# A change to a kernel

A Trainium2 kernel in Tile. Each change is traced through the code before it is run; then its result is given, and at the end why.

## The reference

~~~python
import jax, jax.numpy as jnp
from jax import lax
import numpy as np
D_MODEL = 1024
BATCH = 1
SEQ = 1024
DEPTH = 1
POOL_WINDOWS = (2, 4, 8, 16)
POOL_WIDTH = D_MODEL // 2
POOL_GROUP = POOL_WIDTH // len(POOL_WINDOWS)
N_HEADS = 8
QK_NOPE = 64
QK_ROPE = 32
QK_HEAD = QK_NOPE + QK_ROPE
V_HEAD = 64
ATTN_WIDTH = N_HEADS * V_HEAD
Q_LORA = D_MODEL // 4
KV_LORA = D_MODEL // 8
MIX_WIDTH = POOL_WIDTH + ATTN_WIDTH
IN_SPLITS = (POOL_WIDTH, POOL_WIDTH, Q_LORA, KV_LORA, QK_ROPE, ATTN_WIDTH)
IN_WIDTH = sum(IN_SPLITS)
ROPE_THETA = 10000.0
Q_BLOCK = 128
EPS = 1e-6
kernel_name = "hybrid_pool_mla_adaln_encoder_layer"
def rmsnorm(x, g):
    xf = x.astype(jnp.float32)
    r = lax.rsqrt(jnp.mean(xf * xf, axis=-1, keepdims=True) + EPS)
    return (xf * r).astype(x.dtype) * g
def rope_tables(positions):
    inv = ROPE_THETA ** (-jnp.arange(0, QK_ROPE, 2, dtype=jnp.float32) / QK_ROPE)
    ang = positions.astype(jnp.float32)[..., None] * inv
    return jnp.cos(ang)[:, :, None, :], jnp.sin(ang)[:, :, None, :]
def apply_rope(x, cos, sin):
    x1, x2 = jnp.split(x, 2, axis=-1)
    cos = cos.astype(x.dtype)
    sin = sin.astype(x.dtype)
    return jnp.concatenate([x1 * cos - x2 * sin, x2 * cos + x1 * sin], axis=-1)
def multiscale_pool(u, pool_w, pool_scale):
    B, S, P = u.shape
    uf = u.astype(jnp.float32)
    cs = jnp.concatenate([jnp.zeros((B, 1, P), jnp.float32), jnp.cumsum(uf, axis=1)], axis=1)
    t = jnp.arange(S)
    outs = []
    for gi, w in enumerate(POOL_WINDOWS):
        lo = jnp.clip(t - w // 2, 0, S)
        hi = jnp.clip(t + (w - w // 2), 0, S)
        csg = cs[..., gi * POOL_GROUP:(gi + 1) * POOL_GROUP]
        cnt = (hi - lo).astype(jnp.float32)[None, :, None]
        mean = (jnp.take(csg, hi, axis=1) - jnp.take(csg, lo, axis=1)) / cnt
        diff = (mean - uf[..., gi * POOL_GROUP:(gi + 1) * POOL_GROUP]).astype(u.dtype)
        outs.append(jnp.einsum('bsc,cd->bsd', diff, pool_w[gi]))
    return jnp.concatenate(outs, axis=-1) * pool_scale
def latent_attention(q_lat, kv_lat, k_rope_raw, cos, sin, g_q_lat, w_uq, g_kv_lat, w_ukv, g_qnorm, g_knorm):
    B, S, _ = q_lat.shape
    q = jnp.einsum('bsr,rd->bsd', rmsnorm(q_lat, g_q_lat), w_uq).reshape(B, S, N_HEADS, QK_HEAD)
    kv = jnp.einsum('bsr,rd->bsd', rmsnorm(kv_lat, g_kv_lat), w_ukv).reshape(B, S, N_HEADS, QK_NOPE + V_HEAD)
    k_nope, v = kv[..., :QK_NOPE], kv[..., QK_NOPE:]
    k_rope = jnp.broadcast_to(k_rope_raw[:, :, None, :], (B, S, N_HEADS, QK_ROPE))
    k = jnp.concatenate([k_nope, k_rope], axis=-1)
    q = rmsnorm(q, g_qnorm)
    k = rmsnorm(k, g_knorm)
    q = jnp.concatenate([q[..., :QK_NOPE], apply_rope(q[..., QK_NOPE:], cos, sin)], axis=-1)
    k = jnp.concatenate([k[..., :QK_NOPE], apply_rope(k[..., QK_NOPE:], cos, sin)], axis=-1)
    scale = QK_HEAD ** -0.5
    nblk = S // Q_BLOCK
    qb = q.reshape(B, nblk, Q_BLOCK, N_HEADS, QK_HEAD).transpose(1, 0, 2, 3, 4)
    def attend(qblk):
        s = jnp.einsum('bqhd,bkhd->bhqk', qblk, k, preferred_element_type=jnp.float32) * scale
        p = jax.nn.softmax(s, axis=-1)
        return jnp.einsum('bhqk,bkhd->bqhd', p.astype(v.dtype), v)
    o = lax.map(attend, qb)
    return o.transpose(1, 0, 2, 3, 4).reshape(B, S, ATTN_WIDTH)
def setup_inputs(seed: int = 0) -> dict:
    key = jax.random.key(seed)
    ks = jax.random.split(key, 20)
    L, D = DEPTH, D_MODEL
    nrm = lambda k, shape, fan: jax.random.normal(k, shape, jnp.float32) * fan ** -0.5
    gain = lambda k, shape: 1.0 + 0.05 * jax.random.normal(k, shape, jnp.float32)
    return {
        "x": jax.random.normal(ks[0], (BATCH, SEQ, D), jnp.float32),
        "c": jax.random.normal(ks[1], (BATCH, D), jnp.float32),
        "positions": jnp.tile(jnp.arange(SEQ, dtype=jnp.int32)[None, :], (BATCH, 1)),
        "ada_w": nrm(ks[2], (L, D, 3 * D), D) * 0.5,
        "ada_b": 0.02 * jax.random.normal(ks[3], (L, 3 * D), jnp.float32),
        "norm_g": gain(ks[4], (L, D)),
        "w_in": nrm(ks[5], (L, D, IN_WIDTH), D),
        "pool_w": nrm(ks[6], (L, len(POOL_WINDOWS), POOL_GROUP, POOL_GROUP), POOL_GROUP),
        "pool_scale": gain(ks[7], (L, POOL_WIDTH)),
        "g_q_lat": gain(ks[8], (L, Q_LORA)),
        "w_uq": nrm(ks[9], (L, Q_LORA, N_HEADS * QK_HEAD), Q_LORA),
        "g_kv_lat": gain(ks[10], (L, KV_LORA)),
        "w_ukv": nrm(ks[11], (L, KV_LORA, N_HEADS * (QK_NOPE + V_HEAD)), KV_LORA),
        "g_qnorm": gain(ks[12], (L, QK_HEAD)),
        "g_knorm": gain(ks[13], (L, QK_HEAD)),
        "w_out": nrm(ks[14], (L, MIX_WIDTH, D), MIX_WIDTH),
    }
def reference(x, c, positions, ada_w, ada_b, norm_g, w_in, pool_w, pool_scale, g_q_lat, w_uq,
              g_kv_lat, w_ukv, g_qnorm, g_knorm, w_out):
    cos, sin = rope_tables(positions)
    offs = list(np.cumsum(IN_SPLITS)[:-1])
    h = x
    c_act = jax.nn.silu(c)
    for l in range(DEPTH):
        mod = jnp.einsum('bd,de->be', c_act, ada_w[l]) + ada_b[l]
        shift, scale, gate = jnp.split(mod, 3, axis=-1)
        xn = rmsnorm(h, norm_g[l]) * (1.0 + scale[:, None, :]) + shift[:, None, :]
        proj = jnp.einsum('bsd,de->bse', xn, w_in[l])
        u_pool, g_pool, q_lat, kv_lat, k_rope_raw, g_attn = jnp.split(proj, offs, axis=-1)
        y_pool = multiscale_pool(u_pool, pool_w[l], pool_scale[l]) * jax.nn.silu(g_pool)
        y_attn = latent_attention(q_lat, kv_lat, k_rope_raw, cos, sin, g_q_lat[l], w_uq[l],
                                  g_kv_lat[l], w_ukv[l], g_qnorm[l], g_knorm[l]) * jax.nn.silu(g_attn)
        y = jnp.einsum('bsm,md->bsd', jnp.concatenate([y_pool, y_attn], axis=-1), w_out[l])
        h = h + gate[:, None, :] * y
    return h
_drawn_inputs = setup_inputs
def setup_inputs(seed=0):
    import zlib
    import numpy as np
    out = dict(_drawn_inputs(seed))
    spreads = {}
    factors = {'ada_b': 5.407,
     'norm_g': 5.913,
     'pool_scale': 8.0,
     'g_q_lat': 8.0,
     'w_uq': 4.902,
     'g_kv_lat': 8.0,
     'g_qnorm': 8.0,
     'g_knorm': 8.0}
    for name, (base, spread) in spreads.items():
        noise = np.random.default_rng([zlib.crc32(name.encode()), seed]).standard_normal(out[name].shape)
        drawn = base * np.exp(spread * noise) if base else spread * noise
        out[name] = __import__('jax').numpy.asarray(drawn.astype(out[name].dtype))
    for name, factor in factors.items():
        out[name] = (out[name] * factor).astype(out[name].dtype)
    return out
~~~

## The kernel

This version passes the check below. Parts that the changes do not touch are left out, as marked.

~~~python
from contextlib import ExitStack
import concourse.bass as bass
import concourse.tile as tile
from concourse import mybir
from concourse._compat import with_exitstack
from concourse.masks import make_identity
F32 = mybir.dt.float32
F32R = mybir.dt.float32r
F16 = mybir.dt.float16
I32 = mybir.dt.int32
AF = mybir.ActivationFunctionType
ALU = mybir.AluOpType
AX = mybir.AxisListType
PSUM = bass.MemoryType.PSUM
P = 128
S = 1024
D = 1024
NK = 8
H = 8
LAT = 416
HD = 96
HW = 97
VW = 130
EPS = 1e-6
WINDOWS = (2, 4, 8, 16)
MAGIC = 12582912.0
TWO_PI_PARTS = (6.28125, 0.001934051513671875, 1.255422830581665e-06, 2.430839973754928e-10)
INV_2PI = 0.15915494309189535
GC = 384
XH = 6
XS = (0, 1)
YX = (1, 2)
SMK = 0
SQ = 512
TBK = 4
YS = (8, 9, 10, 11, 12, 13)
NF = 6
LAG = 6
RR = (2,)
RSP = (1, 2, 3, 4)
RSL = ()
YT = (4, 5)
AF0 = (1,)
AFL = (2, 6)
ON = 2
GTG = ("xl5", "xh6", "xl6", "xh7")
RT = ("xh4", "xl4", "xh5", "xh1")
LN2 = 0.6931471805599453
SM_AB, SM_NG, SM_GL, SM_PS, SM_INV, SM_EDGE, SM_N = 0, 24, 32, 35, 39, 55, 119
@with_exitstack
def body(ctx, tc, small, cond, xT, ada_sc, ada_sh, ada_gt, w_lat, w_fm, pool_w, w_uq, w_ukv, gains, pos, w_out, out):
    nc = tc.nc
    V, A, G, T, SY = nc.vector, nc.scalar, nc.gpsimd, nc.tensor, nc.sync
    def f32(ap):
        return ap.bitcast(F32)
    cp = ctx.enter_context(tc.tile_pool(name="const", bufs=1))
    wp = ctx.enter_context(tc.tile_pool(name="wring", bufs=2))
    xp = ctx.enter_context(tc.tile_pool(name="xsplit", bufs=1))
    def const(shape, name, dt=F32):
        return cp.tile(shape, dt, tag=name, name=name)
    sm = const([P, SM_N], "small")
    adab_s = sm[:, SM_AB:SM_AB + 24]
    ng_s = sm[:, SM_NG:SM_NG + 8]
    glat_s = sm[:, SM_GL:SM_GL + 3]
    ps_s = sm[:, SM_PS:SM_PS + 4]
    inv_s = sm[:, SM_INV:SM_INV + 16]
    edge_s = sm[:, SM_EDGE:SM_EDGE + 64]
    ident = const([P, P], "ident")
    make_identity(nc, ident)
    identr = const([P, P], "identr", F32R)
    V.tensor_copy(identr, ident)
    ones = const([P, P], "ones")
    V.memset(ones, 1.0)
    ebias = const([P, 1], "ebias")
    V.memset(ebias, 6.0 * LN2)
    ab1 = const([P, NK], "ab1")
    a_col = const([P, NK], "a_col")
    shift = const([P, NK], "shift")
    gate = const([P, NK], "gate")
    rstd = const([P, NK], "rstd")
    rb = const([P, S], "rb")
    bias_fm = const([P, 12], "bias_fm")
    vsc = const([P, 1], "vsc")
    ksc = const([P, 1], "ksc")
    esc = const([P, 1], "esc")
    nesc = const([P, 1], "nesc")
    xh = [xp.tile([P, S], F32R, tag=f"xh{k}", name=f"xh{k}") for k in range(NK)]
    xl = [xp.tile([P, S], F32R, tag=f"xl{k}", name=f"xl{k}") for k in range(NK)]
    def mod_col(dst, w, cb):
        V.scalar_tensor_tensor(w, w, 1.0, cb, ALU.mult, ALU.mult, accum_out=dst)
    def rsqrt0(y, v):
        V.tensor_scalar(y.bitcast(I32), v.bitcast(I32), 1, None, ALU.logical_shift_right)
        V.tensor_scalar(y.bitcast(I32), y.bitcast(I32), -1.0, 1597463007.0, ALU.mult, ALU.add)
    def rsqrt_(tmp, dst, ssq, n, d):
        v, t = tmp[:, 0, :n], tmp[:, 1, :n]
        V.tensor_scalar(v, ssq, 1.0 / d, EPS, ALU.mult, ALU.add)
        rsqrt0(dst, v)
        for _ in range(3):
            V.tensor_tensor(t, dst, dst, ALU.mult)
            V.scalar_tensor_tensor(t, t, -0.5, v, ALU.mult, ALU.mult)
            V.scalar_tensor_tensor(dst, t, 1.5, dst, ALU.add, ALU.mult)
    pre = ctx.enter_context(ExitStack())
    bank = pre.enter_context(tc.tile_pool(name="psB", bufs=7, space=PSUM))
    smallp = pre.enter_context(tc.tile_pool(name="psC", bufs=1, space=PSUM))
    def bk(name):
        return bank.tile([P, 512], F32, tag="b", name=name)
    def sbk(name):
        return smallp.tile([P, 512], F32, tag="sm", name=name)
    fm_ps = {}
    def fm_weights(i):
        raw = wp.tile([P, NK, P], F32, tag="raw", name=f"fraw{i}")
        SY.dma_start(raw, w_fm[i])
        hi = wp.tile([P, NK, P], F32R, tag="whi", name=f"whi{i}")
        lo = wp.tile([P, NK, P], F32R, tag="wlo", name=f"wlo{i}")
        for k in range(NK):
            ak = a_col[:, k:k + 1]
            A.activation(hi[:, k, :], raw[:, k, :], AF.Copy, scale=ak)
            V.scalar_tensor_tensor(lo[:, k, :], raw[:, k, :], ak, f32(hi[:, k, :]), ALU.mult, ALU.subtract)
        return raw, hi, lo
    def fm_bias(i, pb):
        G.tensor_tensor(pb, pb, shift.unsqueeze(2).broadcast_to([P, NK, P]), ALU.mult)
        for n in (4, 2, 1):
            G.tensor_tensor(pb[:, :n], pb[:, :n], pb[:, n:2 * n], ALU.add)
        psb = sbk(f"psb{i}")
        T.matmul(psb[:, 0:1], pb[:, 0, :], ones[:, 0:1], start=True, stop=True)
        V.tensor_copy(bias_fm[:, i:i + 1], psb[:, 0:1])
    def fm_mm(i, hi, lo, k0=0, k1=NK):
        if k0 == 0:
            fm_ps[i] = [bk(f"fps{i}_{n}") for n in range(2)]
        ps = fm_ps[i]
        for k in range(k0, k1):
            for j, (w, x_) in enumerate(((hi, xh), (hi, xl), (lo, xh))):
                for n in range(2):
                    T.matmul(ps[n], w[:, k, :], x_[k][:, n * 512:(n + 1) * 512],
                             start=(k == 0 and j == 0), stop=(k == NK - 1 and j == 2))
        return ps
    fm_w = {}
    def fm_tile(i):
        if i not in fm_w:
            fm_w[i] = fm_weights(i)
        raw, hi, lo = fm_w.pop(i)
        if i + 1 < 12:
            fm_w[i + 1] = fm_weights(i + 1)
        ps = fm_mm(i, hi, lo)
        fm_bias(i, raw)
        return ps
    tab = ctx.enter_context(ExitStack())
    tb = tab.enter_context(tc.tile_pool(name="tab", bufs=1, side="right"))
    TA = tb.tile([P, NK, 32], F32, tag="TA", name="TA")
    TB = tb.tile([P, NK, 32], F32, tag="TB", name="TB")
    krr = tb.tile([P, NK, 32], F32, tag="krr", name="krr")
    rqk = tb.tile([P, 2, NK, H], F32, tag="rqk", name="rqk")
    up = ctx.enter_context(ExitStack())
    mp = up.enter_context(tc.tile_pool(name="mid", bufs=1, side="right"))
    lat = mp.tile([P, NK, LAT], F32, tag="lat", name="lat")
    rlat = mp.tile([P, 2, NK], F32, tag="rlat", name="rlat")
    gn = rb[:, 704:896].rearrange("p (i c) -> p i c", i=2)
    ggk = mp.tile([P, 64], F32, tag="ggk", name="ggk")
    gqr, gkr = gn[:, 0, 64:], gn[:, 1, 64:]
    KA = krr
    KB = mp.tile([P, NK, 32], F32, tag="KB", name="KB")
    pos_i = mp.tile([P, NK], I32, tag="pos_i", name="pos_i")
    posf = mp.tile([P, NK], F32, tag="posf", name="posf")
    wu_tags = ("wuqh", "wuql", "wkvh", "wkvl")
    with ExitStack() as pa:
        ap = pa.enter_context(tc.tile_pool(name="pA", bufs=1))
        cb = ap.tile([P, D], F32, tag="cb", name="cb")
# ... lines 168 to 170 left out
        wlh = [ap.tile([P, LAT], F32R, tag=f"wlh{k}", name=f"wlh{k}") for k in range(NK)]
        wll = [ap.tile([P, LAT], F32R, tag=f"wll{k}", name=f"wll{k}") for k in range(NK)]
        wlr = [ap.tile([P, LAT], F32, tag=f"wlr{k}", name=f"wlr{k}") for k in range(NK)]
        sumsq = ap.tile([P, S], F32, tag="sumsq", name="sumsq")
        a_raw = ap.tile([P, NK], F32, tag="a_raw", name="a_raw")
        sh_raw = ap.tile([P, NK], F32, tag="sh_raw", name="sh_raw")
        NT1 = 7
        lps = [bk(f"lps{t}") for t in range(NT1)]
        def lat_mm(ps, t, k, passes=(0, 1, 2)):
            ts_ = slice(t * P, (t + 1) * P)
            for i in passes:
                l, r = ((xh, wlh), (xh, wll), (xl, wlh))[i]
                T.matmul(ps[:, :LAT], l[k][:, ts_], r[k], start=(k == 0 and i == 0),
                         stop=(k == NK - 1 and i == 2))
        ascs = []
        for k in range(NK):
            pool, tag = (wp, "raw") if k in (0, 1, 6, 7) else (mp, wu_tags[k - 2])
            ascs.append(pool.tile([P, D], F32, tag=tag, name=f"asc{k}"))
        def lat_prep(k):
            xr = ap.tile([P, S], F32, tag="xr", name=f"xr{k}", bufs=3)
# ... lines 191 to 197 left out
            V.tensor_scalar(a_col[:, k:k + 1], a_raw[:, k:k + 1], ab1[:, k:k + 1], ng_s[:, k:k + 1],
                            ALU.add, ALU.mult)
            A.activation(xh[k], xr, AF.Copy)
            G.tensor_tensor(xl[k], xr, f32(xh[k]), ALU.subtract)
            A.activation(wlh[k], wlr[k], AF.Copy, scale=a_col[:, k:k + 1])
            V.scalar_tensor_tensor(wll[k], wlr[k], a_col[:, k:k + 1], f32(wlh[k]), ALU.mult, ALU.subtract)
            return xr
        def lat_sq(k, xr):
            if k == 0:
                A.activation(sumsq, xr, AF.Square)
            else:
                sq = ap.tile([P, S], F32, tag="sq", name=f"sq{k}", bufs=2)
                A.activation(sq, xr, AF.Square)
                for eng, c_ in ((V, slice(0, SQ)), (G, slice(SQ, S))):
                    eng.tensor_tensor(sumsq[:, c_], sumsq[:, c_], sq[:, c_], ALU.add)
        def small_loads():
            SY.dma_start(gn, gains)
            SY.dma_start(pos_i, pos)
        def tables():
            V.tensor_tensor(ggk, gn[:, 0, 0:64], gn[:, 1, 0:64], ALU.mult)
            gm = rb[:, 512:704].rearrange("p (i c) -> p i c", i=3)
            p2 = ap.tile([P, 4], F32, tag="p2", name="p2")
# ... lines 220 to 248 left out
            for ta, tb_, g in ((TA, TB, gqr), (KA, KB, gkr)):
                for hf in range(2):
                    c_ = slice(hf * 16, hf * 16 + 16)
                    gb = g[:, c_].unsqueeze(1).broadcast_to([P, NK, 16])
                    V.tensor_tensor(ta[:, :, c_], cs, gb, ALU.mult)
                    V.tensor_tensor(tb_[:, :, c_], sn, gb, ALU.mult)
        xrs = {0: lat_prep(0)}
        for k in range(NK):
# ... lines 257 to 266 left out
        for t in range(NT1):
            A.activation(lat[:, t, :], lps[t][:, :LAT], AF.Copy)
        fraw0, fhi0, flo0 = fm_weights(0)
        pst = sbk("pst")
        for t in range(NK):
            T.matmul(pst[:, t:t + 1], sumsq[:, t * P:(t + 1) * P], ones[:, 0:1], start=True, stop=True)
        rsqrt_(ap.tile([P, 2, NK], F32, tag="rx", name="rx"), rstd, pst[:, :NK], NK, D)
        lp7 = bk("lps7")
        for k in range(NK):
            lat_mm(lp7, 7, k)
        A.activation(lat[:, 7, :], lp7[:, :LAT], AF.Copy)
        for d in range(NK):
            if d < 4:
                ash = mp.tile([P, D], F32, tag=wu_tags[d], name=f"ash{d}")
            elif d < 7:
                ash = ap.tile([P, D], F32, tag="xr", name=f"ash{d}", bufs=3)
            else:
                ash = ap.tile([P, D], F32, tag="sq", name=f"ash{d}", bufs=2)
# ... lines 285 to 289 left out
        for t in range(NK):
            dg = ap.tile([P, P], F32, tag="dg", name=f"dg{t}", bufs=3)
            V.tensor_scalar(dg, ident, rstd[:, t:t + 1], None, ALU.mult)
            if t % 4 == 0:
                pr = bk(f"pr{t}")
            T.matmul(pr[:, (t % 4) * P:(t % 4 + 1) * P], ones, dg, start=True, stop=True)
            if t % 4 == 3:
                A.activation(rb[:, (t - 3) * P:(t + 1) * P], pr, AF.Copy)
        fm_mm(0, fhi0, flo0, 5, 8)
        fm_w[1] = fm_weights(1)
        lacc = ap.tile([P, LAT], F32, tag="lacc", name="lacc")
        for k in range(NK):
            if k == 0:
                V.tensor_scalar(lacc, wlr[k], shift[:, 0:1], None, ALU.mult)
            else:
                V.scalar_tensor_tensor(lacc, wlr[k], shift[:, k:k + 1], lacc, ALU.mult, ALU.add)
        pbl = sbk("pbl")
        T.matmul(pbl[:, :LAT], ones, lacc, start=True, stop=True)
        lbias = lacc
        A.activation(lbias, pbl[:, :LAT], AF.Copy)
        lssq = const([P, 2, NK], "lssq")
        for t in range(NK):
            V.scalar_tensor_tensor(lat[:, t, :], lat[:, t, :], rstd[:, t:t + 1], lbias, ALU.mult, ALU.add)
            for j, (c0, c1) in enumerate(((0, 256), (256, 384))):
                jk = ap.tile([P, 256], F32, tag="ljk", name=f"ljk{t}{j}", bufs=2)
                A.activation(jk[:, :c1 - c0], lat[:, t, c0:c1], AF.Square, accum_out=lssq[:, j, t:t + 1])
        wuqh = mp.tile([P, 2, 768], F32R, tag="wuqh", name="wuqh")
        wuql = mp.tile([P, 2, 768], F32R, tag="wuql", name="wuql")
        wkvh = mp.tile([P, 1024], F32R, tag="wkvh", name="wkvh")
        wkvl = mp.tile([P, 1024], F32R, tag="wkvl", name="wkvl")
        for k in range(2):
            uqr = ap.tile([P, 768], F32, tag="xr", name=f"uqr{k}", bufs=3)
            SY.dma_start(uqr, w_uq[:, k, :])
            A.activation(wuqh[:, k, :], uqr, AF.Copy, scale=glat_s[:, k:k + 1])
            V.scalar_tensor_tensor(wuql[:, k, :], uqr, glat_s[:, k:k + 1], f32(wuqh[:, k, :]),
                                   ALU.mult, ALU.subtract)
        ukr = ap.tile([P, 1024], F32, tag="xr", name="ukr", bufs=3)
        SY.dma_start(ukr, w_ukv)
        A.activation(wkvh, ukr, AF.Copy, scale=glat_s[:, 2:3])
        V.scalar_tensor_tensor(wkvl, ukr, glat_s[:, 2:3], f32(wkvh), ALU.mult, ALU.subtract)
        rsqrt_(cp.tile([P, 2, NK], F32, tag="rq", name="rq"), rlat[:, 0, :], lssq[:, 0, :], NK, 256)
        rsqrt_(cp.tile([P, 2, NK], F32, tag="rk", name="rk"), rlat[:, 1, :], lssq[:, 1, :], NK, 128)
        sqv = ap.tile([P, 512], F32, tag="sq", name="sqv", bufs=2)
        A.activation(sqv, ukr[:, 512:], AF.Square, scale=glat_s[:, 2:3])
        pv = sbk("pv")
        T.matmul(pv, ones, sqv, start=True, stop=True)
        vmx = const([P, 1], "vmx")
        V.tensor_reduce(vmx, pv, AX.X, ALU.max)
        V.tensor_scalar(vmx, vmx, float(P), 1e-30, ALU.mult, ALU.max)
        vbits = const([P, 1], "vbits")
# ... lines 340 to 343 left out
    qp = ctx.enter_context(tc.tile_pool(name="qkv", bufs=1, reuse_waits="tile"))
    QT = qp.tile([P, NK, H, HD], F32, tag="QT", name="QT")
    KT = qp.tile([P, NK, H, HD], F32, tag="KT", name="KT")
    VT = qp.tile([P, NK, H, VW], F16, tag="VT", name="VT")
    G.memset(VT[:, :, :, 64:65], 1.0)
    yp = [qp.tile([P, S], F32, tag="yp0", name="yp0")]
    upl = up.enter_context(tc.tile_pool(name="pU", bufs=1, side="right"))
    ssq = upl.tile([P, 2, NK, H], F32, tag="ssq", name="ssq")
    kr2 = upl.tile([P, NK], F32, tag="kr2", name="kr2")
    rkv = upl.tile([P, NK], F32, tag="rkv", name="rkv")
    V.tensor_scalar(rkv, rlat[:, 1, :], vsc, None, ALU.mult)
    def rope_key():
        V.tensor_tensor(KA, lat[:, :, 384:416], KA, ALU.mult)
        V.tensor_tensor(KB, lat[:, :, 384:416], KB, ALU.mult)
        V.tensor_tensor(krr[:, :, 0:16], KA[:, :, 0:16], KB[:, :, 16:32], ALU.subtract)
        V.tensor_tensor(krr[:, :, 16:32], KA[:, :, 16:32], KB[:, :, 0:16], ALU.add)
    def rb_mul(dst, ps):
        for n in range(2):
            V.tensor_tensor(dst[:, n * 512:(n + 1) * 512], ps[n], rb[:, n * 512:(n + 1) * 512], ALU.mult)
    def up_tr(t):
        pt = sbk(f"pt{t}")
        for j in range(3):
            T.transpose(pt[:, j * P:(j + 1) * P], lat[:, t, j * P:(j + 1) * P], ident)
        lth = upl.tile([P, 3, P], F32R, tag="lth", name=f"lth{t}", bufs=2)
        ltl = upl.tile([P, 3, P], F32R, tag="ltl", name=f"ltl{t}", bufs=2)
        p3 = pt[:, :384].rearrange("p (j c) -> p j c", j=3)
        A.activation(lth, p3, AF.Copy)
        V.tensor_tensor(ltl, p3, f32(lth), ALU.subtract)
        return lth, ltl
    def up_tok(t, lth, ltl):
        rq = rlat[:, 0, t:t + 1]
        rk = rlat[:, 1, t:t + 1]
        for n in range(2):
# ... lines 377 to 382 left out
            pqv = pq[:, :384].rearrange("p (h d) -> p h d", h=4)
            A.activation(QT[:, t, n * 4:n * 4 + 4, :], pqv, AF.Copy, scale=rq)
            A.activation(pqv, pqv, AF.Square, scale=rq)
            V.tensor_reduce(ssq[:, 0, t, n * 4:n * 4 + 4], pqv, AX.X, ALU.add)
# ... lines 387 to 394 left out
        A.activation(pkv[0], pkv[0], AF.Square, scale=rk)
        V.tensor_reduce(ssq[:, 1, t, :], pkv[0], AX.X, ALU.add)
        A.activation(VT[:, t, :, 0:64], pkv[1], AF.Copy, scale=rkv[:, t:t + 1])
        V.scalar_tensor_tensor(VT[:, t, :, 65:129], pkv[1], rkv[:, t:t + 1], VT[:, t, :, 0:64],
                               ALU.mult, ALU.subtract)
        jk = upl.tile([P, 32], F32, tag="jk", name=f"jk{t}", bufs=2)
        A.activation(jk, lat[:, t, 384:416], AF.Square, accum_out=kr2[:, t:t + 1])
    def up_norm():
        V.tensor_tensor(ssq[:, 1], ssq[:, 1], kr2.unsqueeze(2).broadcast_to([P, NK, H]), ALU.add)
        tmp = upl.tile([P, 2, P], F32, tag="lth", name="rh", bufs=2)
        rsqrt_(tmp, rqk.rearrange("p a t h -> p (a t h)"), ssq.rearrange("p a t h -> p (a t h)"), 2 * NK * H, 96)
        V.tensor_scalar(rqk[:, 0], rqk[:, 0], 128.0 * HD ** -0.5, None, ALU.mult)
        V.tensor_scalar(rqk[:, 1], rqk[:, 1], ksc, None, ALU.mult)
# ... lines 408 to 413 left out
    for t in range(NK):
        if t == 2:
            fm_w[2] = fm_weights(2)
        nxt = up_tr(t + 1) if t + 1 < NK else None
        up_tok(t, *lt)
        lt = nxt
    A.activation(yp[0], yp[0], AF.Silu, bias=bias_fm[:, 0:1])
# ... lines 421 to 423 left out
    gp = ctx.enter_context(tc.tile_pool(name="gates", bufs=1, reuse_waits="tile"))
    yp += [gp.tile([P, S], F32, tag=f"yp{i}", name=f"yp{i}") for i in range(1, 4)]
    dpx = ctx.enter_context(ExitStack())
    dp = dpx.enter_context(tc.tile_pool(name="pD", bufs=1, side="right", reuse_waits="tile"))
    def pool_sums(gi, ps):
        w = WINDOWS[gi]
        u = dp.tile([P, S + 16], F32, tag="t0", name=f"u{gi}")
# ... lines 431 to 434 left out
        A.activation(uc, uc, AF.Identity, bias=bias_fm[:, 2 * gi + 1:2 * gi + 2])
        s_ = gp.tile([P, S + 16], F32, tag="gT0", name=f"s{gi}_0")
        G.tensor_tensor(s_[:, 1:S + 15], u[:, 0:S + 14], u[:, 1:S + 15], ALU.add)
        lo_, m = 1, 1
        for lev in range(gi):
            n_ = gp.tile([P, S + 16], F32, tag=f"gT{1 - lev % 2}", name=f"s{gi}_{lev + 1}")
            l2, h2 = lo_ + m, S + 16 - lo_ - m
            G.tensor_tensor(n_[:, l2:h2], s_[:, l2 - m:h2 - m], s_[:, l2 + m:h2 + m], ALU.add)
            s_, lo_, m = n_, l2, m * 2
        hw = w // 2
        V.tensor_tensor(s_[:, 8:8 + hw], s_[:, 8:8 + hw], edge_s[:, gi * 16:gi * 16 + hw], ALU.mult)
# ... lines 446 to 449 left out
        dh = gp.tile([P, S], F32R, tag="gT2", name=f"dh{gi}")
        dl = gp.tile([P, S], F32R, tag="gT3", name=f"dl{gi}")
        A.activation(dh, sc, AF.Copy)
        V.tensor_tensor(dl, sc, f32(dh), ALU.subtract)
        return dh, dl
    def pool_map(gi, dh, dl):
        pwr = dp.tile([P, P], F32, tag="pwr", name=f"pwr{gi}")
        SY.dma_start(pwr, pool_w[gi])
        pwh = dp.tile([P, P], F32R, tag="pwh", name=f"pwh{gi}")
        pwl = dp.tile([P, P], F32R, tag="pwl", name=f"pwl{gi}")
# ... lines 460 to 462 left out
        for n in range(2):
            c_ = slice(n * 512, (n + 1) * 512)
            pp = bk(f"pps{gi}{n}")
            for j, (w_, d_) in enumerate(((pwh, dh), (pwh, dl), (pwl, dh))):
                T.matmul(pp, w_, d_[:, c_], start=(j == 0), stop=(j == 2))
            V.scalar_tensor_tensor(sg[:, c_], pp, ps_s[:, gi:gi + 1], sg[:, c_], ALU.mult, ALU.mult)
    def up_tail(t):
        V.tensor_tensor(QT[:, t], QT[:, t], rqk[:, 0, t, :].unsqueeze(2).broadcast_to([P, H, HD]), ALU.mult)
        V.tensor_tensor(KT[:, t, :, 0:64], KT[:, t, :, 0:64],
                        rqk[:, 1, t, :].unsqueeze(2).broadcast_to([P, H, 64]), ALU.mult)
        V.tensor_tensor(KT[:, t, :, 64:], krr[:, t, :].unsqueeze(1).broadcast_to([P, H, 32]),
                        rqk[:, 1, t, :].unsqueeze(2).broadcast_to([P, H, 32]), ALU.mult)
        ra = dp.tile([P, H, 32], F32, tag="ra", name=f"ra{t}")
        rbt = dp.tile([P, H, 32], F32, tag="rbt", name=f"rbt{t}")
        V.tensor_tensor(ra, QT[:, t, :, 64:], TA[:, t, :].unsqueeze(1).broadcast_to([P, H, 32]), ALU.mult)
        V.tensor_tensor(rbt, QT[:, t, :, 64:], TB[:, t, :].unsqueeze(1).broadcast_to([P, H, 32]), ALU.mult)
        V.tensor_tensor(QT[:, t, :, 64:80], ra[:, :, 0:16], rbt[:, :, 16:32], ALU.subtract)
        V.tensor_tensor(QT[:, t, :, 80:96], ra[:, :, 16:32], rbt[:, :, 0:16], ALU.add)
    pend = None
    for gi in range(4):
        if gi == 0:
            up_tail(0)
        else:
            rb_mul(yp[gi], fm_tile(2 * gi))
            A.activation(yp[gi], yp[gi], AF.Silu, bias=bias_fm[:, 2 * gi:2 * gi + 1])
        ps = fm_tile(2 * gi + 1) if gi else fm_ps[1]
        if pend is not None:
            pool_map(*pend)
        pend = (gi, *pool_sums(gi, ps))
# ... lines 492 to 494 left out
    up_tail(7)
    gT = [None] * 4
    def gate_tile(i, ps):
        gT[i] = gp.tile([P, S], F32, tag=f"gT{i}", name=f"gT{i}")
        rb_mul(gT[i], ps)
        A.activation(gT[i], gT[i], AF.Silu, bias=bias_fm[:, 8 + i:9 + i])
    gate_tile(0, fm_tile(8))
    ps = fm_tile(9)
# ... lines 503 to 507 left out
    dp = dpx.enter_context(tc.tile_pool(name="pD2", bufs=1, side="right", reuse_waits="tile"))
    ep = ctx.enter_context(tc.tile_pool(name="pE", bufs=2, reuse_waits="tile"))
    qs, ks = {}, {}
    srcs = {}
    def src_init(b, tiles):
        srcs[b] = tiles
        for w in range(2):
            V.memset(tiles[w][:, :, :, 0:1], 0.0)
            V.memset(tiles[w][:, :, :, HW:], 0.0)
        V.memset(tiles[1][:, 0, :, 0:1], 1.0)
    def conv_hi(h, w, t0=0, t1=NK):
        V.tensor_copy(srcs[h % 2][w][:, 0, t0:t1, 1:HW], (QT, KT)[w][:, t0:t1, h, :])
    def conv_lo(h, w, eng, t0=0, t1=NK):
        s_ = srcs[h % 2][w]
        eng.tensor_tensor(s_[:, 1, t0:t1, 1:HW], (QT, KT)[w][:, t0:t1, h, :], s_[:, 0, t0:t1, 1:HW], ALU.subtract)
    def turn(h, w):
        if w == 0 and h > 1:
            G.memset(srcs[h % 2][0][:, 0, 0:4, 0:1], 0.0)
        if h == 0:
            d_ = (dp.tile([P, 2, S], F16, tag="t2", name="q0") if w == 0 else
                  dp.tile([P, 2, S], F16, tag="t3", name="k0"))
        else:
            d_ = xp.tile([P, 2, S], F16, tag=f"x{'hl'[w]}{h % 3}", name=f"{'qk'[w]}{h}")
        SY.dma_start_transpose(d_.rearrange("p a (t c) -> p (a t) c", c=P),
                               srcs[h % 2][w].rearrange("p a t c -> p (a t c)"))
        (qs, ks)[w][h] = (d_[:, 0], d_[:, 1])
    mx0 = ep.tile([P, 4, 2], F32, tag="mx", name="mx0")
    def first_max(qt, n):
        ps = bk(f"rs0{qt}{n}")
        T.matmul(ps, qs[0][0][:HW, qt * P:(qt + 1) * P], ks[0][0][:HW, n * 512:(n + 1) * 512],
                 start=True, stop=True)
        V.tensor_reduce(mx0[:, qt, n:n + 1], ps, AX.X, ALU.max)
    def prep_max(h, qt):
        ps = rsp.tile([P, 2, 512], F32, tag="r", name=f"rs{h}{qt}")
        for n in range(2):
            T.matmul(ps[:, n], qs[h][0][:HW, qt * P:(qt + 1) * P], ks[h][0][:HW, n * 512:(n + 1) * 512],
                     start=True, stop=True)
        s_ = srcs[h % 2][0]
        V.tensor_reduce(s_[:, 0, qt, 0:1], ps, AX.XY, ALU.max, negate=True)
        if qt == 3:
            SY.dma_start_transpose(qs[h][0][:, 0:512].rearrange("p (t c) -> p t c", c=P),
                                   s_[:, 0, 0:4, :].rearrange("p t c -> p (t c)"))
    def first_row():
        nm = ep.tile([P, 4], F32R, tag="nm", name="nm0")
        V.tensor_reduce(nm, mx0, AX.X, ALU.max, negate=True)
        ps = bk("row0")
        for i in range(4):
            T.matmul(ps[0:1, i * P:(i + 1) * P], nm[:, i:i + 1], identr, start=True, stop=True)
        A.activation(qs[0][0][0:1, 0:512], ps[0:1, :], AF.Copy)
    src_init(0, [dp.tile([P, 2, NK, P], F16, tag=f"t{w}", name=f"src0{w}") for w in range(2)])
    for w in (1, 0):
        conv_hi(0, w)
        conv_lo(0, w, V)
        turn(0, w)
    gate_tile(2, fm_tile(10))
    raw, hi, lo = fm_w.pop(11)
    for j in range(8):
# ... lines 565 to 568 left out
        if j == 4:
            src_init(1, [xp.tile([P, 2, NK, P], F16, tag=f"x{a}3", name=f"src1{a}") for a in "hl"])
            for w in (1, 0):
                conv_hi(1, w)
                conv_lo(1, w, G)
                turn(1, w)
        if j == 6:
            first_row()
    fm_bias(11, raw)
    gT[3] = gp.tile([P, S], F32, tag="gT3", name="gT3")
    rb_mul(gT[3], ps)
    pre.close()
    ctx.enter_context(tc.manual_schedule())
    stp = ctx.enter_context(tc.tile_pool(name="psS", bufs=2, space=PSUM, reuse_waits="tile"))
    avp = ctx.enter_context(tc.tile_pool(name="psV", bufs=1, space=PSUM, reuse_waits="tile"))
    rsp = ctx.enter_context(tc.tile_pool(name="psR", bufs=1, space=PSUM, reuse_waits="tile"))
    jobs = [(h, st_ // 4, st_ % 4) for h in range(H) for st_ in range(8)]
    stt, pfs, pas, pts, bps = {}, {}, {}, {}, {}
    rings = {"a": [0, (xp, "xl5"), (xp, "xh6"), (xp, "xl6"), (xp, "xh7"), (wp, "whi")],
             "t": [0, (wp, "wlo"), (wp, "wlo"), (dp, "t2"), (dp, "t3")]}
    def a_tile(r, shape, name):
        ring = rings[r]
        pool, tag = ring[1 + ring[0] % (len(ring) - 1)]
        ring[0] += 1
        return pool.tile(shape, F16, tag=tag, name=name)
    def scores(i, n):
        h, hf, j = jobs[i]
        if n == 0:
            pool, tag = (rsp, "r") if hf and j in RR else (stp, "st")
            stt[i] = pool.tile([P, 2, 512], F32, tag=tag, name=f"st{h}{hf}{j}")
        qh_, ql_ = qs[h]
        kh_, kl_ = ks[h]
        if hf == 0:
            kt = j * 2 + n
            for a, (l, r) in enumerate(((kh_, qh_), (kh_, ql_), (kl_, qh_))):
                T.matmul(stt[i][:, n], l[:HW, kt * P:(kt + 1) * P], r[:HW, 0:512], start=(a == 0), stop=(a == 2))
            return
        qt = 4 + j
        for a, (l, r) in enumerate(((qh_, kh_), (qh_, kl_), (ql_, kh_))):
            T.matmul(stt[i][:, n], l[:HW, qt * P:(qt + 1) * P], r[:HW, n * 512:(n + 1) * 512],
                     start=(a == 0), stop=(a == 2))
        if n:
            bps[i] = ep.tile([P, 1], F32, tag="bp", name=f"bp{h}{j}")
            V.tensor_reduce(bps[i], stt[i], AX.XY, ALU.max)
            V.tensor_scalar(bps[i], bps[i], nesc, 6.0 * LN2, ALU.mult, ALU.add)
    def expo(i):
        h, hf, j = jobs[i]
        pfs[i] = xp.tile([P, 2, 512], F32, tag=("xh4", "xl4", "xh5")[i % 3], name=f"p{h}{hf}{j}")
        A.activation(pfs[i], stt.pop(i), AF.Exp, bias=bps.pop(i) if hf else ebias, scale=esc)
    def p_hi(i):
        h, hf, j = jobs[i]
        pas[i] = a_tile("a", [P, 2, 2, 512], f"ph{h}{hf}{j}")
        A.activation(pas[i][:, 0], pfs[i], AF.Copy)
    def p_lo(i, eng, c_):
        eng.tensor_tensor(pas[i][:, 1, :, c_], pfs[i][:, :, c_], pas[i][:, 0, :, c_], ALU.subtract)
    def p_turn(i):
        h, hf, j = jobs[i]
        if hf:
            pts[i] = a_tile("t", [P, 2 * NK, P], f"pt{h}{j}")
            SY.dma_start_transpose(pts[i], pas.pop(i).rearrange("p a n c -> p (a n c)"))
    avt = {}
    opair = {}
    def attend(i, n):
        h, hf, j = jobs[i]
        if j == 0 and n == 0:
            avt[0] = avp.tile([P, 2, 512], F32, tag="av", name=f"av{h}{hf}")
        def acc(qt, kt, hi, lo):
            o_ = avt[0][:, qt // 2, (qt % 2) * 256:(qt % 2) * 256 + 129]
            T.matmul(o_, hi, VT[:, kt, h, 0:129], start=kt == 0 and qt % 2 == 0, stop=False, skip_group_check=True)
            T.matmul(o_[:, 0:65], lo, VT[:, kt, h, 0:65], start=False, stop=kt == NK - 1, skip_group_check=True)
        if hf == 0:
            for qt in range(4):
                c_ = slice(qt * P, (qt + 1) * P)
                acc(qt, j * 2 + n, pas[i][:, 0, n, c_], pas[i][:, 1, n, c_])
            if n:
                pas.pop(i)
        else:
            for kt in range(4 * n, 4 * n + 4):
                acc(j, kt, pts[i][:, kt], pts[i][:, NK + kt])
    ovs = {}
    def out_copy(i):
        h, hf, _ = jobs[i]
        a4 = avt[0].rearrange("p b (i c) -> p (b i) c", i=2)
        ov = ovs[h, hf] = rb[:, hf * 512:hf * 512 + 260].rearrange("p (i c) -> p i c", i=4)
        A.activation(ov, a4[:, :, 64:129], AF.Copy)
        V.tensor_tensor(ov[:, :, 1:], a4[:, :, 0:64], ov[:, :, 1:], ALU.add)
    def out_norm(i):
        h, hf, _ = jobs[i]
        ov = ovs.pop((h, hf))
        rec = ep.tile([P, 4, 1], F32, tag="rec", name=f"rec{h}{hf}")
        V.tensor_scalar(rec, ov[:, :, 0:1], vsc, None, ALU.mult)
        V.reciprocal(rec, rec)
        if h % 2 == 0 and hf == 0:
            opair[0] = xp.tile([P, 2, 4, P], F32, tag="xl7", name=f"op{h}")
        V.tensor_tensor(opair[0][:, hf, :, (h % 2) * 64:(h % 2) * 64 + 64], ov[:, :, 1:],
                        rec.broadcast_to([P, 4, 64]), ALU.mult)
    last = []
    def out_tr(i, pt=None):
        h, hf, _ = jobs[i]
        pt = rsp.tile([P, 2, 512], F32, tag="r", name=f"yt{h}{hf}")[:, 0] if pt is None else pt
        for j in range(4):
            T.transpose(pt[:, j * P:(j + 1) * P], opair[0][:, hf, j, :], ident)
        c_ = slice(hf * 512, hf * 512 + 512)
        if h < H - 1:
            V.tensor_tensor(gT[h // 2][:, c_], pt, gT[h // 2][:, c_], ALU.mult)
        else:
            if hf == 0:
                last.append(dp.tile([P, S], F32, tag="t0", name="ylast"))
            V.tensor_copy(last[0][:, c_], pt)
    yh, yl = [None] * NK, [None] * NK
    yq, yk = [], []
    def y_split(k, halves=(0, 1), parts=(0, 1)):
        if not yq:
            yq.append(qp.tile([P, 6, S], F32R, tag="QT", name="yq"))
            yk.append(qp.tile([P, 6, S], F32R, tag="KT", name="yk"))
        if 0 in halves and 0 in parts and k < 6:
            t_, j = (yq, yk)[k // 3][0], 2 * (k % 3)
            yh[k], yl[k] = t_[:, j], t_[:, j + 1]
        elif 0 in halves and 0 in parts:
            pool, th, tl = ((xp, "xh0", "xl0"), (dp, "t1", "t2"))[k - 6]
            yh[k] = pool.tile([P, S], F32R, tag=th, name=f"yh{k}")
            yl[k] = pool.tile([P, S], F32R, tag=tl, name=f"yl{k}")
        y = (yp + gT)[k]
        c_ = slice(halves[0] * 512, halves[-1] * 512 + 512)
        if 0 in parts:
            A.activation(yh[k][:, c_], y[:, c_], AF.Copy)
        if 1 in parts:
            V.tensor_tensor(yl[k][:, c_], y[:, c_], f32(yh[k][:, c_]), ALU.subtract)
    ow = {}
    def out_load(d):
        raw = wp.tile([P, NK, P], F32, tag="raw", name=f"oraw{d}")
        SY.dma_start(raw, w_out[d])
        ow[d] = [raw]
    def out_split(d, halves=(0, 1), parts=(0, 1), eng=V):
        if 0 in halves and 0 in parts:
            for m, tag in enumerate(("whi", "wlo")):
                ow[d].append(xp.tile([P, NK, P], F32R, tag=f"x{'hl'[m]}{d + 2}", name=f"o{tag}{d}") if d < 2 else
                             wp.tile([P, NK, P], F32R, tag=tag, name=f"o{tag}{d}"))
        raw, hi, lo = ow[d]
        c_ = slice(halves[0] * 4, halves[-1] * 4 + 4)
        if 0 in parts:
            A.activation(hi[:, c_], raw[:, c_], AF.Copy)
        if 1 in parts:
            eng.tensor_tensor(lo[:, c_], raw[:, c_], f32(hi[:, c_]), ALU.subtract)
    gc = {}
    def gate_cols(d):
        agt = xp.tile([P, D], F32, tag=GTG[d % 4], name=f"agt{d}")
        SY.dma_start(agt, ada_gt[d])
        gc[d] = agt
    extra = {}
    XE = G
    def at(h, step, f, *a):
        extra.setdefault((h, step), []).append((f, a))
    at(4, 0, out_load, 0)
    at(4, 0, out_load, 1)
    for n in range(2):
        for part in range(2):
            for d in range(2):
                at(XH + d, XS[part] + 4 * n, out_split, d, (n,), (part,), XE)
            at(6 + n, YX[part] + 4 - 4 * n, y_split, 0, (n,), (part,))
    xr, ps = {}, {}
    def res_load(d):
        xr[d] = xp.tile([P, S], F32, tag=RT[d % 4], name=f"xres{d}")
        SY.dma_start(xr[d], xT[d])
    def new(d):
        pool, tag = (stp, "st") if d % 3 else (rsp, "r")
        t_ = pool.tile([P, 2, 512], F32, tag=tag, name=f"ops{d}")
        ps[d] = [t_[:, 0], t_[:, 1]]
    def fill(d, k0, k1, ns=(0, 1)):
        hi, lo = ow[d][1:]
        for k in range(k0, k1):
            for j, (w_, y_) in enumerate(((hi, yh), (hi, yl), (lo, yh))):
                for n in ns:
                    T.matmul(ps[d][n], w_[:, k, :], y_[k][:, n * 512:(n + 1) * 512],
                             start=(k == 0 and j == 0), stop=(k == NK - 1 and j == 2))
    def out_end(d, n):
        c_ = slice(n * 512, n * 512 + 512)
        V.scalar_tensor_tensor(xr[d][:, c_], ps[d][n], gate[:, d:d + 1], xr[d][:, c_], ALU.mult, ALU.add)
        if d == NK - 1:
            SY.dma_start(out[d][:, c_], xr[d][:, c_])
        elif n:
            SY.dma_start(out[d], xr[d])
    at(7, 8, new, 0)
    for k in range(NF):
        at(7, 8 + k, fill, 0, k, k + 1)
    for k in range(1, 7):
        at(7, YS[k - 1], y_split, k)
    for i in range(len(jobs) + LAG + 1):
        live = i < len(jobs)
        h, step = i // 8, i % 8
        a_ = i - LAG
        av_ok = 0 <= a_ < len(jobs)
        rsu = RSP.index(step) if live and h + 1 < H and step in RSP else None
        e_ = i - 1 if 0 <= i - 1 < len(jobs) else None
        if 0 <= i - 3 < len(jobs):
            p_lo(i - 3, V, slice(GC, 512))
            pfs.pop(i - 3)
            p_turn(i - 3)
        if av_ok and step in AF0:
            attend(a_, 0)
        if live:
            scores(i, 0)
        if rsu is not None and step not in RSL:
            prep_max(h + 1, rsu)
        if live and h + 2 < H and step < 4:
            c_ = (1 - step // 2, step % 2 * 4, step % 2 * 4 + 4)
            conv_hi(h + 2, *c_)
            conv_lo(h + 2, c_[0], G, *c_[1:])
            if step % 2:
                turn(h + 2, c_[0])
        n_ = a_ - (ON if live else 1)
        if 0 <= n_ < len(jobs) and jobs[n_][2] == 3 and jobs[n_][:2] in ovs:
            out_norm(n_)
        if e_ is not None and jobs[e_][1] == 0:
            expo(e_)
        if 0 <= i - 2 < len(jobs):
            p_hi(i - 2)
            p_lo(i - 2, G, slice(0, GC))
        if e_ is not None and jobs[e_][1]:
            expo(e_)
        if av_ok and step not in AF0 + AFL:
            attend(a_, 0)
        if live:
            scores(i, 1)
        if av_ok and step in AFL:
            attend(a_, 0)
        if rsu is not None and step in RSL:
            prep_max(h + 1, rsu)
        y_ = next((a_ - YT[hf] for hf in (0, 1) if 0 <= a_ - YT[hf] < len(jobs) and
                   jobs[a_ - YT[hf]][1:] == (hf, 3) and jobs[a_ - YT[hf]][0] % 2), None)
        if y_ is not None:
            out_tr(y_, None if live else stp.tile([P, 2, 512], F32, tag="st", name="yt7")[:, 0])
        if av_ok:
            attend(a_, 1)
            if jobs[a_][2] == 3:
                out_copy(a_)
        for f, a in extra.pop((min(h, H - 1), i - 8 * min(h, H - 1)), []):
            f(*a)
    assert not extra
    fill(0, NF, 7)
    out_tr(len(jobs) - 1, avp.tile([P, 2, 512], F32, tag="av", name="ytl")[:, 0])
    A.activation(gT[3], gT[3], AF.Silu, bias=bias_fm[:, 11:12])
    cb2 = dp.tile([P, D], F32, tag="t3", name="cb2")
    SY.dma_start(cb2, cond)
    A.activation(cb2, cb2, AF.Silu)
    V.tensor_tensor(gT[3], last[0], gT[3], ALU.mult)
    y_split(7)
    for d in range(2):
        res_load(d)
    out_load(2)
    for d in range(4):
        gate_cols(d)
    new(1)
    fill(1, 0, 4)
    fill(0, 7, 8)
    for d in range(NK):
        mod_col(gate[:, d:d + 1], gc.pop(d), cb2)
        if d + 4 < NK:
            gate_cols(d + 4)
        if d == 3:
            out_split(2)
    V.tensor_tensor(gate, gate, adab_s[:, 16:24], ALU.add)
    fill(1, 4, 8)
    for d in range(2, NK):
        if d + 1 < NK:
            out_load(d + 1)
        res_load(d)
        new(d)
        if d == 2:
            fill(2, 0, 8)
            for n in range(2):
                out_end(0, n)
            out_split(3)
            for n in range(2):
                out_end(1, n)
                out_end(2, n)
            continue
        for ns in ((0,), (1,)) if d == NK - 1 else ((0, 1),):
            fill(d, 0, 8, ns)
        if d + 1 < NK:
            out_split(d + 1)
        for n in range(2):
            out_end(d, n)
_INV = [1.0, 0.5623413324356079, 0.3162277638912201, 0.17782793939113617, 0.10000000149011612,
        0.05623413249850273, 0.03162277489900589, 0.017782794311642647, 0.009999999776482582,
        0.005623413249850273, 0.003162277629598975, 0.0017782794311642647, 0.0010000000474974513,
        0.000562341301701963, 0.0003162277571391314, 0.00017782794020604342]
def _layout(x, c, positions, ada_w, ada_b, norm_g, w_in, pool_w, pool_scale, g_q_lat, w_uq,
            g_kv_lat, w_ukv, g_qnorm, g_knorm, w_out):
    import numpy as np
    def cols(v):
        return v.reshape(-1, P).T
# ... lines 861 to 892 left out
def kernel(**inputs):
# ... lines 894 to 900 left out
    for name, a in arrays.items():
        feed[f"in_{name}"] = a
        args.append(nc.dram_tensor(f"in_{name}", a.shape, mybir.dt.from_np(a.dtype), kind="ExternalInput").ap())
    args.append(nc.dram_tensor("out_0_dram", (NK, P, S), F32, kind="ExternalOutput").ap())
# ... lines 905 to 909 left out
~~~

## The check

Each version is built for the chip and then run in the instruction-level simulator with its race detector on. The run must end, and the outputs must be finite and agree with the reference within bounds. A version can fail by a data race, a semaphore race, a deadlock, NaN or inf, wrong values, a read of memory that it has not written, or a refusal by the build. The simulator fills memory that was never written with NaN and refuses most reads of bytes that still belong to an earlier tile. Tile gives a tile its slot at its first write; tiles of one tag take their slots in the order in which the code first writes them, while other ready work may be reordered; a deadlock over slots is found when the kernel is built. The race detector takes semaphore waits and drains, with what follows from them, as order. Queue order serves between TensorE's matmuls and transposes, except in the row-tile case below; on another engine it does not order a compute instruction's write after an earlier compute instruction's read, whatever the distance. It also counts as data races, when nothing orders them, two engines on one PSUM bank and 32-partition quadrant, reads included; two matmuls from different row tiles of one tiling mode into one bank and quadrant; and two Pool instructions in which different Q7 cores both read or both write the same 16 partitions, the cores being counted from each operand's start partition. A wait on an engine's compute instruction covers its earlier compute instructions. Most reads of SBUF or PSUM bytes last written under another tensor's name are refused, padding included.

## Change 1, to the kernel above

~~~diff
--- before.py
+++ after.py
@@ -38,11 +38,12 @@
 LAG = 6
 RR = (2,)
 RSP = (1, 2, 3, 4)
-RSL = ()
-YT = (4, 5)
-AF0 = (1,)
+RSL = (1, 2, 3, 4)
+AF0 = (1, 5)
 AFL = (2, 6)
-ON = 2
+ON = (2, 3)
+TS = (4, 6)
+VH = (4, 5, 6, 7)
 GTG = ("xl5", "xh6", "xl6", "xh7")
 RT = ("xh4", "xl4", "xh5", "xh1")
 LN2 = 0.6931471805599453
@@ -618,7 +619,8 @@
     def p_hi(i):
         h, hf, j = jobs[i]
         pas[i] = a_tile("a", [P, 2, 2, 512], f"ph{h}{hf}{j}")
-        A.activation(pas[i][:, 0], pfs[i], AF.Copy)
+        c_ = slice(0, GC if i % 8 in VH else 512)
+        A.activation(pas[i][:, 0, :, c_], pfs[i][:, :, c_], AF.Copy)
     def p_lo(i, eng, c_):
         eng.tensor_tensor(pas[i][:, 1, :, c_], pfs[i][:, :, c_], pas[i][:, 0, :, c_], ALU.subtract)
     def p_turn(i):
@@ -663,18 +665,18 @@
         V.tensor_tensor(opair[0][:, hf, :, (h % 2) * 64:(h % 2) * 64 + 64], ov[:, :, 1:],
                         rec.broadcast_to([P, 4, 64]), ALU.mult)
     last = []
-    def out_tr(i, pt=None):
-        h, hf, _ = jobs[i]
-        pt = rsp.tile([P, 2, 512], F32, tag="r", name=f"yt{h}{hf}")[:, 0] if pt is None else pt
-        for j in range(4):
-            T.transpose(pt[:, j * P:(j + 1) * P], opair[0][:, hf, j, :], ident)
-        c_ = slice(hf * 512, hf * 512 + 512)
+    def out_tr(h, hfs, pt):
+        for hf in hfs:
+            for j in range(4):
+                T.transpose(pt[:, hf, j * P:(j + 1) * P], opair[0][:, hf, j, :], ident)
+        c_ = slice(hfs[0] * 512, hfs[-1] * 512 + 512)
+        pv = pt[:, hfs[0]:hfs[-1] + 1].rearrange("p b c -> p (b c)")
         if h < H - 1:
-            V.tensor_tensor(gT[h // 2][:, c_], pt, gT[h // 2][:, c_], ALU.mult)
+            V.tensor_tensor(gT[h // 2][:, c_], pv, gT[h // 2][:, c_], ALU.mult)
         else:
-            if hf == 0:
+            if not last:
                 last.append(dp.tile([P, S], F32, tag="t0", name="ylast"))
-            V.tensor_copy(last[0][:, c_], pt)
+            V.tensor_copy(last[0][:, c_], pv)
     yh, yl = [None] * NK, [None] * NK
     yq, yk = [], []
     def y_split(k, halves=(0, 1), parts=(0, 1)):
@@ -761,11 +763,16 @@
         rsu = RSP.index(step) if live and h + 1 < H and step in RSP else None
         e_ = i - 1 if 0 <= i - 1 < len(jobs) else None
         if 0 <= i - 3 < len(jobs):
+            if (i - 3) % 8 in VH:
+                V.tensor_copy(pas[i - 3][:, 0, :, GC:], pfs[i - 3][:, :, GC:])
             p_lo(i - 3, V, slice(GC, 512))
             pfs.pop(i - 3)
             p_turn(i - 3)
         if av_ok and step in AF0:
             attend(a_, 0)
+            attend(a_, 1)
+            if jobs[a_][2] == 3:
+                out_copy(a_)
         if live:
             scores(i, 0)
         if rsu is not None and step not in RSL:
@@ -774,11 +781,12 @@
             c_ = (1 - step // 2, step % 2 * 4, step % 2 * 4 + 4)
             conv_hi(h + 2, *c_)
             conv_lo(h + 2, c_[0], G, *c_[1:])
-            if step % 2:
-                turn(h + 2, c_[0])
-        n_ = a_ - (ON if live else 1)
-        if 0 <= n_ < len(jobs) and jobs[n_][2] == 3 and jobs[n_][:2] in ovs:
-            out_norm(n_)
+        if live and h + 2 < H and step in TS:
+            turn(h + 2, 1 - TS.index(step))
+        for hf in range(2):
+            for n_ in (a_ - ON[hf],) if live else range(a_ - ON[hf], a_):
+                if 0 <= n_ < len(jobs) and jobs[n_][1:] == (hf, 3) and jobs[n_][:2] in ovs:
+                    out_norm(n_)
         if e_ is not None and jobs[e_][1] == 0:
             expo(e_)
         if 0 <= i - 2 < len(jobs):
@@ -794,19 +802,19 @@
             attend(a_, 0)
         if rsu is not None and step in RSL:
             prep_max(h + 1, rsu)
-        y_ = next((a_ - YT[hf] for hf in (0, 1) if 0 <= a_ - YT[hf] < len(jobs) and
-                   jobs[a_ - YT[hf]][1:] == (hf, 3) and jobs[a_ - YT[hf]][0] % 2), None)
-        if y_ is not None:
-            out_tr(y_, None if live else stp.tile([P, 2, 512], F32, tag="st", name="yt7")[:, 0])
-        if av_ok:
+        if av_ok and step not in AF0:
             attend(a_, 1)
             if jobs[a_][2] == 3:
                 out_copy(a_)
+        if live and step == 0 and h in (2, 4, 6):
+            out_tr(h - 1, (0, 1), rsp.tile([P, 2, 512], F32, tag="r", name=f"yt{h}"))
+        if i == 68:
+            out_tr(H - 1, (0,), stp.tile([P, 2, 512], F32, tag="st", name="yt8"))
         for f, a in extra.pop((min(h, H - 1), i - 8 * min(h, H - 1)), []):
             f(*a)
     assert not extra
     fill(0, NF, 7)
-    out_tr(len(jobs) - 1, avp.tile([P, 2, 512], F32, tag="av", name="ytl")[:, 0])
+    out_tr(H - 1, (1,), avp.tile([P, 2, 512], F32, tag="av", name="ytl"))
     A.activation(gT[3], gT[3], AF.Silu, bias=bias_fm[:, 11:12])
     cb2 = dp.tile([P, D], F32, tag="t3", name="cb2")
     SY.dma_start(cb2, cond)
~~~

### Trace

1. The diff, hunk by hunk.
- Constants: `RSL` becomes (1,2,3,4), `AF0` becomes (1,5), `ON` becomes a pair, `TS` and `VH` are new, and `YT` goes.
- `p_hi`: for job steps in `VH`, ScalarE writes only columns 0:GC of the `pas` high part.
- `out_tr`: now takes a head, the halves and a whole two-bank tile. It reads `opair[0]` (tag `xl7`) and writes `gT` or `ylast`.
- Loop, job i-3: a VectorE copy fills the high columns GC:512.
- Loop, `AF0`: both halves of `attend` and `out_copy` run before `scores(i, 0)`.
- `turn` moves to steps 4 and 6. `out_norm` is selected per half.
- The `y_` selection is removed. `out_tr(h - 1, (0, 1), ...)` runs at step 0 of h in (2, 4, 6), and half 0 of head 7 runs at i == 68.
- Tail: `out_tr(H - 1, (1,), ...)` on the `av` tile.

2. `p_hi` and the new copy. Job 4 (head 0, half 1, j 0): at i=6 `p_hi(4)` writes high columns 0:384, and GpSimd's `p_lo(4, G, slice(0, GC))` reads exactly those. At i=7 `V.tensor_copy(pas[4][:, 0, :, GC:], pfs[4][:, :, GC:])` writes 384:512, and then `p_lo(.., V, slice(GC, 512))` reads them. `pfs.pop(i - 3)` follows both, and `p_turn` comes after. All 512 columns are written under the tile's own name. F32 to F16 in SBUF is legal on VectorE. Job 3 (i % 8 = 3) takes the full width. This closes.

3. Does the `a` ring of five slots still turn over? Tile i+5 is first written at loop i+7, and half-0 job i is attended at loop i+6. For half 1, `p_turn` reads `pas` at loop i+3. In `AF0` steps the attend only moves earlier within its loop step. No slot cycle arises here.

4. `attend` in `AF0`. At step 5, a_ = i-6 has step 7, that is half 1, j 3. `pts[a_]` was made at loop a_+3, so it exists. `out_copy` follows both halves, and the later `if av_ok and step not in AF0` prevents a second run. At step 6 the next j 0 job takes the single `av` slot, after the `out_copy` reads. At step 1 the same holds for half 0, with the next tile at step 2. This closes.

5. `turn` at steps 4 and 6. `conv_hi/conv_lo` run at steps 0,1 for w=1 and 2,3 for w=0. `turn(h+2, 1 - TS.index(step))` gives w=1 at step 4 and w=0 at step 6, each after its source is whole. `prep_max(h+1, ..)` uses `srcs[(h+1) % 2]`, the other pair, and `qs[h+1]`, which was turned in the previous head. The destination tag `x{hl}{h % 3}` last held head h-1, whose scores are over, or at h=0 and h=1 a split input. This closes.

6. `prep_max` after `scores(i, 1)`. Tag `r` has one slot. At steps 1 to 4 its tile is reduced at once. At step 6 (j 2 in `RR`) the scores tile takes it, and it is consumed by `expo` at the next step. At step 0 of the next head `yt{h}` can take the slot. No cycle.

7. When is each half normalised? `jobs` has eight entries per head, and `a_ = i - 6`. Half 0 of head 0 is job 3: `a_ - 2 = 3` gives i=11. Half 1 is job 7: `a_ - 3 = 7` gives i=16. Head 1: job 11 gives i=19, and job 15 gives i=24. Each `out_copy` precedes: job 11 at i=17, job 15 at i=21.

8. What has `opair[0]` received when `out_tr` runs? `live and step == 0 and h in (2, 4, 6)` with `h, step = i // 8, i % 8` first holds at i=16, h=2. The call is `out_tr(1, (0, 1), ...)`. Nothing in the loop rebinds h before this line; the new inner loops rebind `hf` and `n_`. At i=16, a_ = 10 = (head 1, half 0, j 2), so head 1 is still being attended, and its norms come at i=19 and i=24. The removed code ran half 0 at i=21 (`a_ - 4 = 11`) and half 1 at i=26 (`a_ - 5 = 15`), each after its norm.

9. Which bytes are read? `out_norm` writes `opair[0][:, hf, :, (h % 2) * 64:(h % 2) * 64 + 64]`. Head 0 fills columns 0:64 of each group of 128. Head 1 should fill 64:128, but it has written none of them. `T.transpose(pt[:, hf, j * P:(j + 1) * P], opair[0][:, hf, j, :], ident)` reads all 128 columns. The tile was created for head 0 in tag `xl7`, whose slot earlier held the split-input tile `xl7`. No other printed line writes columns 64:128 under the name `op0` before this read.

10. Could a dependency make the transpose wait for the later norm? Tile orders a read against earlier traced writes. The writes by head 1 are traced after the read, so they become write-after-read successors. `tc.manual_schedule()` gives no line that moves them forward. The read therefore meets bytes belonging to the earlier tile on every schedule.

11. The same holds at h=4 (i=32) and h=6 (i=48): heads 3 and 5 are unfinished.

12. Tail. Job 59 (head 7, half 0) is copied at i=65 (step 1). At i=66 the range 58..59 normalises it, and at i=68 `out_tr(7, (0,))` follows. Job 63 is copied at i=69 and normalised at i=70 by `range(61, 64)`; the tail transposes it afterwards. `if not last` creates `ylast` once. Shapes: `pv` is 512 or 1024 columns and matches `c_`. This part closes.

13. Weighing. No slot cycle or illegal operand appears, so the build should finish. The head-pair transpose at i=16 reads half of every `opair` group before head 1 writes it, in slot `xl7` where another tile's data still lies. The refused read should come before any wrong `gT` value can reach the output. Lines left out do not touch this loop. The forecast is a refused read of stale or unwritten bytes.

Verdict before the run: it reads memory that it has not written, or goes out of bounds (chance of passing: 3 in 100).

### Result

The version gave wrong values.

~~~text
output 0 (1, 1024, 1024): relative error 1.382e-01 (under 2e-2 is asked for); farthest at (0, 296, 504): -122.81674194335938 for -30.734458923339844
~~~

## Trying a fix

Steps 8 to 11 already find this fault, but the columns read early gave wrong values instead of a refusal. The relative error 1.382e-01 and the -122.8 for -30.7 fit `gT[0]`, `gT[1]` and `gT[2]` scaled by stale odd-head columns. Step 0 of heads 3, 5, 7 follows both norms.

~~~diff
--- before.py
+++ after.py
@@ -807,6 +807,6 @@
             if jobs[a_][2] == 3:
                 out_copy(a_)
-        if live and step == 0 and h in (2, 4, 6):
-            out_tr(h - 1, (0, 1), rsp.tile([P, 2, 512], F32, tag="r", name=f"yt{h}"))
+        if live and step == 0 and h in (3, 5, 7):
+            out_tr(h - 2, (0, 1), rsp.tile([P, 2, 512], F32, tag="r", name=f"yt{h}"))
         if i == 68:
             out_tr(H - 1, (0,), stp.tile([P, 2, 512], F32, tag="st", name="yt8"))
~~~

Heads 1, 3 and 5 are normalised at i=19/24, 35/40 and 51/56, and transposed at 24, 40 and 56, before the next pair takes `xl7` at 27, 43 and 59. The single `r` slot is free then: its scores tile is read by `expo` one step earlier, and `prep_max` starts at step 1. `gT[2]` is complete before `y_split(6)`. The remaining risk is a second fault hidden behind the wrong values. Chance of passing: 89 in 100.

The patched version passed the check.

The run confirms that moving the pair transpose to step 0 of heads 3, 5 and 7 cures the fault; the patched version was not run on a chip. Heads 1, 3 and 5 still each get one `out_tr` call over both halves, and head 7 keeps its two, as the change intended. Against change 1, the `gT` multiply comes eight steps later. That is the first step 0 whose transpose follows both norms of the odd head. The printed code shows no other place to mend.

## Why change 1 failed

The rule that decides is Tile's: a read traced before its producer is not ordered after it. Before the change, `YT = (4, 5)` counted from the attended job `a_`, so each half was transposed only after its own norm. A chip executing the failing program would also compute from the wrong columns (not run).

The trace in hindsight. Steps 8, 9 and 11 found the cause. The false part is step 13's refused read before any wrong `gT` value. Step 10 holds as to order. Its "bytes belonging to the earlier tile" holds for the values left in the slot, but the run did not refuse the read of them.

It was assumed that the refusal acts on every read of such bytes. The message shows no refusal; the stated check says that most reads of bytes last written under another name are refused, so this read was not one of them.

The printed code did show that the leftovers were written data: `G.tensor_tensor(xl[k], xr, f32(xh[k]), ALU.subtract)` fills all of `xl7`, and both tiles are 4096 bytes per partition. NaN from unwritten memory was thus ruled out, and wrong values were the natural rival to a refusal. Step 13 should have carried that doubt.

To carry over. When a consumer of a tile shared by two pipelined heads is moved to a fixed loop step, compute the loop index of each producer's last write and of the tile's rebinding, and place the read between them. If it falls too early in a reused slot with finite contents, weigh wrong values alongside a refused read.
